# A change to a kernel

A Trainium2 kernel in raw Bass for eight cores. Each change is traced through the code before it is run; then its result is given, and at the end why.

## The inputs

From the reference program:

~~~python
D_MODEL = 1024
BATCH = 1
SEQ = 512
DEPTH = 1
FOX_HEADS = 16
FOX_HEAD_DIM = 64
FOX_WIDTH = FOX_HEADS * FOX_HEAD_DIM
Q_BLOCK = 128
FORGET_BIAS_CENTER = 3.0
GLA_HEADS = 4
GLA_KEY_DIM = D_MODEL // 2
GLA_VAL_DIM = D_MODEL
GLA_HK = GLA_KEY_DIM // GLA_HEADS
GLA_HV = GLA_VAL_DIM // GLA_HEADS
GLA_GATE_RANK = 16
GLA_GATE_NORMALIZER = 16.0
GLA_CHUNK = 64
SPLIT_SIZES = (FOX_WIDTH, FOX_WIDTH, FOX_WIDTH, FOX_HEADS,
               GLA_KEY_DIM, GLA_KEY_DIM, GLA_VAL_DIM, GLA_GATE_RANK, GLA_VAL_DIM,
               D_MODEL, D_MODEL)
IN_COLS = int(sum(SPLIT_SIZES))
SPLIT_POINTS = tuple(int(p) for p in np.cumsum(SPLIT_SIZES)[:-1])
PEER_HEADS = 8
PEER_NKEYS = 128
PEER_N_EXPERTS = PEER_NKEYS * PEER_NKEYS
PEER_QDIM = 256
PEER_HALF = PEER_QDIM // 2
PEER_TOPK = 16
PEER_TOKEN_CHUNK = 128
ALPHA = (2.0 * DEPTH) ** 0.25
BETA = (8.0 * DEPTH) ** -0.25
LN_EPS = 1e-5
RMS_EPS = 1e-6
kernel_name = 'fox_gla_peer_deepnorm_hybrid'
def setup_inputs(seed: int = 0) -> dict:
    key = jax.random.key(seed)
    ks = jax.random.split(key, 20)
    D = D_MODEL
    def nrm(k, shape, scale):
        return jax.random.normal(k, shape, jnp.float32) * scale
    x = nrm(ks[0], (BATCH, SEQ, D), 1.0)
    col_scale = (1.0, 1.0, BETA, 1.0, 1.0, 1.0, BETA, 1.0, 1.0, 1.0, 1.0)
    col_vec = jnp.concatenate([jnp.full((n,), s, jnp.float32) for n, s in zip(SPLIT_SIZES, col_scale)])
    w_in = nrm(ks[1], (DEPTH, D, IN_COLS), D ** -0.5) * col_vec
    b_fgate = FORGET_BIAS_CENTER + nrm(ks[2], (DEPTH, FOX_HEADS), 0.5)
    w_gla_g2 = nrm(ks[3], (DEPTH, GLA_GATE_RANK, GLA_KEY_DIM), GLA_GATE_RANK ** -0.5)
    b_gla_g2 = nrm(ks[4], (DEPTH, GLA_KEY_DIM), 0.1)
    gla_norm_g = 1.0 + nrm(ks[5], (DEPTH, GLA_HV), 0.05)
    w_br_fox = nrm(ks[6], (DEPTH, FOX_WIDTH, D), FOX_WIDTH ** -0.5 * BETA)
    w_br_gla = nrm(ks[7], (DEPTH, GLA_VAL_DIM, D), GLA_VAL_DIM ** -0.5 * BETA)
    w_o = nrm(ks[8], (DEPTH, D, D), D ** -0.5 * BETA)
    ln1_g = 1.0 + nrm(ks[9], (DEPTH, D), 0.05)
    ln1_b = nrm(ks[10], (DEPTH, D), 0.02)
    peer_wq = nrm(ks[11], (DEPTH, D, PEER_HEADS * PEER_QDIM), D ** -0.5)
    peer_subkeys = nrm(ks[12], (DEPTH, PEER_HEADS, 2, PEER_NKEYS, PEER_HALF), PEER_HALF ** -0.5)
    peer_u = nrm(ks[13], (DEPTH, PEER_N_EXPERTS, D), D ** -0.5)
    peer_v = nrm(ks[14], (DEPTH, PEER_N_EXPERTS, D), BETA)
    ln2_g = 1.0 + nrm(ks[15], (DEPTH, D), 0.05)
    ln2_b = nrm(ks[16], (DEPTH, D), 0.02)
    return {'x': x, 'w_in': w_in, 'b_fgate': b_fgate, 'w_gla_g2': w_gla_g2, 'b_gla_g2': b_gla_g2,
            'gla_norm_g': gla_norm_g, 'w_br_fox': w_br_fox, 'w_br_gla': w_br_gla, 'w_o': w_o,
            'ln1_g': ln1_g, 'ln1_b': ln1_b, 'peer_wq': peer_wq, 'peer_subkeys': peer_subkeys,
            'peer_u': peer_u, 'peer_v': peer_v, 'ln2_g': ln2_g, 'ln2_b': ln2_b}
def setup_inputs(seed=0):
    import zlib
    import numpy as np
    out = dict(_drawn_inputs(seed))
    spreads = {}
    factors = {'b_gla_g2': 3.095, 'gla_norm_g': 2.897, 'ln2_b': 2.86}
    for name, (base, spread) in spreads.items():
        noise = np.random.default_rng([zlib.crc32(name.encode()), seed]).standard_normal(out[name].shape)
        drawn = base * np.exp(spread * noise) if base else spread * noise
        out[name] = __import__('jax').numpy.asarray(drawn.astype(out[name].dtype))
    for name, factor in factors.items():
        out[name] = (out[name] * factor).astype(out[name].dtype)
    return out
~~~

## The kernel

This version passes the check below. Parts that the changes do not touch are left out, as marked.

~~~python
from contextlib import ExitStack
import concourse.bass as bass
from concourse import mybir
F32 = mybir.dt.float32
F32R = mybir.dt.float32r
BF16 = mybir.dt.bfloat16
U32 = mybir.dt.uint32
ALU = mybir.AluOpType
ACT = mybir.ActivationFunctionType
AX_X = mybir.AxisListType.X
CORES = 8
P = 128
D = 1024
T = 512
OWN = T // CORES
PAST = T - OWN
TB = T // P
KD = D // P
HALF = 512
COLS = 256
PIECE = KD // 2 * COLS
FOX_HEADS, FOX_DIM = 16, 64
PAIRS = FOX_HEADS // 2
GLA_HEADS, GLA_DK, GLA_DV = 4, 128, 256
SUB = 32
SUBS = OWN // SUB
GATE_NORM = 16.0
RANK = 16
PEER_HEADS, NKEYS, TOPK = 8, 128, 16
HEAD_GROUPS = PEER_HEADS // 2
PICKS = HEAD_GROUPS * TOPK
ALPHA = 2.0 ** 0.25
LN_EPS = 1e-5
RMS_EPS = 1e-6
MASKED = -1e30
LARGEST = 3.0e38
DECAY_CAP = 1e17
KB = 1024
ORDER = [(chunk[:-1], int(chunk[-1])) for chunk in """
    gk0 gq1 fq1 gq0 gk1 fq0 fq2 fk0 fq3 fv0 gog0 gog1 gog2 fk1 gog3 gv0 gv1 fv1 gv2 zg0 gv3 zg1 fk2 zg2 zg3 fk3 bg3
    fv2 bg2 zf0 zf1 bg0 fv3 bg1 zf3 zf2 bf0 bf1 bf2 bf3 wo0 wo1 wo2 wo3 wq0 wq1 wq2 wq3 wq4 wq5 wq6 wq7""".split()]
BY_KEY, BY_ROW, WHOLE = ("gk", "fk"), ("fv",), "wq"
AT = {chunk: n for n, chunk in enumerate(ORDER)}
BY_HALVES = ("bf", "wo")
def pieces():
    order = []
    for name, i in ORDER:
        if name not in BY_HALVES:
            order += [(name, i, 0), (name, i, 1)]
        elif i == 0:
            order += [(name, chunk, half) for half in range(2) for chunk in range(D // COLS)]
    return order
PIECE_ORDER = pieces()
PIECES = len(PIECE_ORDER)
SPLIT_PIECES = 2 * AT[WHOLE, 0]
BEHIND = {
# ... lines 57 to 65 left out
GLA_TURN_BEFORE = 6
EXTRAS = [[(step[:-1], int(step[-1])) for step in BEHIND.get(name + str(i), "").split()] for name, i in ORDER]
def unit_of(name, i, blk=0):
    return (name, 2 * i + blk) if name in BY_KEY + BY_ROW else (name, i if name in ("wo", "wq") else i // 2)
def units():
    begun, first, last = {}, {}, {}
    for n, (name, i, half) in enumerate(PIECE_ORDER):
        for blk in range(2):
            unit = unit_of(name, i, blk)
            begun.setdefault(unit, len(begun))
            first.setdefault(unit, n)
            last[unit] = n
    return begun, first, last
UNIT, FIRST_PIECE, LAST_PIECE = units()
DONE_ORDER = sorted(UNIT, key=lambda unit: (LAST_PIECE[unit], unit[1]))
FOLD_KINDS = ("gog", "zf", "zg", "gv")
GATE_KINDS = ("bf", "bg")
ENDING = [[unit for unit in DONE_ORDER if LAST_PIECE[unit] // 2 == n] for n in range(len(ORDER))]
RING = 4
RAW, MORE_RAW = 6, 4
SPLIT, MORE_SPLIT = 4, 2
RAWS, SPLITS = RAW + MORE_RAW, SPLIT + MORE_SPLIT
GV_END = 2 * AT["gv", 3] + 2
def behind_step(step):
    return 2 * next(n for n, steps in enumerate(EXTRAS) if (step, 0) in steps) + 2
def places(last, count, more):
    held = {s: None for s in range(count)}
    place, before = [], []
    for n in range(last):
        held.update({count + s: GV_END - 1 for s, since in enumerate(more) if since == n})
        s = min(held, key=lambda s: (-1 if held[s] is None else held[s], s))
        place.append(s)
        before.append(held[s])
        held[s] = n
    return place, before
PLACE, BEFORE = places(SPLIT_PIECES + RAWS, RAW,
                       [behind_step("gla_norm") + SPLITS] * 2 + [behind_step("gla_turn") + SPLITS] * 2)
PLACE += range(RAWS, RAWS + PIECES - len(PLACE))
BEFORE += [SPLIT_PIECES - 1] * (PIECES - len(BEFORE))
RAW_KB = [128 + 4 * s for s in range(RAW)] + [192, 104, 84, 88] + [152 + 4 * s for s in range(2 * SPLIT)]
PART, PART_BEFORE = places(SPLIT_PIECES, SPLIT, [GV_END + SPLIT - 1] * MORE_SPLIT)
LEAD = {
    "gq0": 5, "gk1": 0, "fq2": 3, "fk0": 5, "gog0": 5, "gog1": 0, "gog2": 2, "gog3": 6, "gv1": 1, "gv2": 6, "zg0": 5,
    "zg1": 1, "fk2": 5, "zg2": 5, "zg3": 5, "fk3": 6, "bg3": 1, "fv2": 1, "bg2": 6, "zf0": 5, "zf1": 0, "bg0": 6,
    "fv3": 6, "zf3": 6, "zf2": 6, "bf0": 2, "bf2": 3, "bf3": 2, "wo0": 0, "wo1": 2, "wo2": 2, "wo3": 2,
}
SPLIT_AT, done = [], 0
for n, (name, i) in enumerate(ORDER):
    upto = max(done, min(2 * n + 2 + LEAD.get(name + str(i), SPLIT), SPLIT_PIECES))
    SPLIT_AT.append(range(done, upto))
    done = upto
GATHERS = [(group, k) for group in range(HEAD_GROUPS) for k in range(TOPK)]
TILES, TILES_KB, TILE_KB = 14, 64, 8
BATCHES = [(group, first, first + 4) for group in range(HEAD_GROUPS) for first in range(0, TOPK, 4)]
BATCHES[-1:] = [(HEAD_GROUPS - 1, TOPK - 4, TOPK - 2), (HEAD_GROUPS - 1, TOPK - 2, TOPK - 1), (HEAD_GROUPS - 1, TOPK - 1, TOPK)]
MOST = 4
ROUTED_FIRST = 2
ROUTE_BEFORE = {1: 2, 3: 3}
START_WARMING, WARMING = 4, 3
X1_BANK = (7, 5)
WO_BANK = (6, 7, 4, 5)
class Steps:
    def __init__(self, eng, sem):
        self.eng, self.sem, self.total = eng, sem, 0
    def did(self, instruction):
        instruction.then_inc(self.sem, 1)
        self.total += 1
        return self.total
    def then(self, instruction):
        self.did(instruction)
        self.eng.wait_ge(self.sem, self.total)
def decoder_layer(nc, xT, x_rows, x_own, key_bias, w_pieces, w_small, b_fgate, w_g2, b_g2, gla_g, ln1_cols, subkeys,
                  uv_tab, ln2_g, ln2_b, out):
    c8 = nc.dram_tensor("c8_scratch", (FOX_HEADS, T), F32).ap()
    with ExitStack() as ctx:
        ctx.enter_context(nc.allow_non_contiguous_dma(reason="small parameter loads"))
        def sem(name):
            return ctx.enter_context(nc.semaphore(name))
        origin = (nc.sbuf_base + 31) // 32 * 32
        def at(name, shape, dt, kb):
            size = 2 if dt == BF16 else 4
            for n in shape[1:]:
                size *= n
            start = origin + int(kb * KB)
            assert start + size <= 229344, (name, start + size)
            return nc.alloc_sbuf_tensor_at(name, shape, dt, offset=start)
        XRAW = at("xT_raw", [P, KD, T], F32, 0)
        FK = at("fox_kT", [P, PAIRS, T], F32, 0)
        RRAW = at("x_rows_raw", [P, TB, D], F32, 16)
        FV = at("fox_v", [P, TB, D], F32, 16)
        XH = at("xT_hi", [P, KD, T], F32R, 32)
        XL = at("xT_lo", [P, KD, T], F32R, 48)
        RH = at("x_rows_hi", [P, TB, D], F32R, 64)
        RL = at("x_rows_lo", [P, TB, D], F32R, 80)
        pr = [at(f"probs{b}", [P, T], F32, 64 + 2 * b) for b in range(2)]
        PT = [at(f"probsT{b}", [P, TB, P], F32, 68 + 2 * b) for b in range(2)]
        FS = at("foxT_parts", [P, PAIRS, P], F32R, 72)
        ZF = at("fox_gate", [P, D], F32, 76)
        ZG = at("gla_gate", [P, D], F32, 80)
        OG = at("out_gate", [OWN, D], F32, 84)
        GO = at("gla_rows", [OWN, D], F32, 88)
        BR = at("fox_rows_gated", [P, D], F32, 92)
        GK = at("gla_kT", [P, GLA_HEADS, T], F32, 96)
        BS = at("decay_sum", [P, GLA_HEADS, T], F32, 104)
        MG = at("gla_rows_gated", [P, D], F32, 96)
        WR = at("w_o_rows", [P, D], F32, 100)
        gn_row = at("gla_norm_rows", [OWN, GLA_DV], F32, 92)
        squares = at("gla_squares", [OWN, D], F32, 104)
        GS = at("glaT_parts", [P, KD, P], F32R, 108)
# ... lines 175 to 177 left out
        AXS = at("gla_tokens_parts", [P, GLA_HEADS, KD, P], F32R, 112)
        raw = [at(f"piece_raw{s}", [P, PIECE], F32, RAW_KB[s]) for s in range(RAWS)]
        hi = [at(f"piece_hi{s}", [P, PIECE], F32R, 152 + 4 * s if s < SPLIT else 112 + 4 * (s - SPLIT))
              for s in range(SPLITS)]
        lo = [at(f"piece_lo{s}", [P, PIECE], F32R, 168 + 4 * s if s < SPLIT else 120 + 4 * (s - SPLIT))
              for s in range(SPLITS)]
        XS = at("x_own_parts", [P, KD, P], F32R, 184)
        BQ = at("fox_q_blocks", [P, PAIRS, P], F32, 188)
        QR = at("q_rows", [P, D], F32, 192)
        GQR = at("gla_q_rows", [P, HALF], F32, 192)
# ... lines 188 to 197 left out
        ATH = at("gla_scores_hi", [P, TB, COLS], F32R, 96)
        ATL = at("gla_scores_lo", [P, TB, COLS], F32R, 100)
        cb = [at(f"c_rows{b}", [P, T], F32, 196 + 2 * b) for b in range(2)]
        ones = at("ones", [P, T], F32, 196)
        QT = at("q_tilde", [P, GLA_HEADS, OWN], F32, 200)
        QI = at("q_inter", [P, GLA_HEADS, OWN], F32, 201)
        KO = at("k_own", [P, SUBS, GLA_HEADS, OWN], F32, 202)
        fold_tmp = [at(f"fold_lo{b}", [OWN, HALF], F32, 200 + 2 * b) for b in range(2)]
        ident = at("ident", [P, P], F32, 204)
        FF = at("fold", [P, P], F32, 204.5)
        fold_bf = at("fold_bf", [OWN, P], BF16, 205)
        mask_bf = at("mask_bf", [OWN, OWN], BF16, 205.25)
        maskT = at("maskT", [P, OWN], F32, 205.375)
        iota = at("iota", [P, TOPK], F32, 205.625)
        bf_col = at("b_fgate_col", [FOX_HEADS, 1], F32, 205.6875)
        bg_col = at("b_g2_col", [P, GLA_HEADS], F32, 205.71875)
# ... lines 214 to 224 left out
        MS = at("mergedT_parts", [P, KD, P], F32R, 32)
        XN = at("x_own_rows", [P, D], F32, 36)
# ... lines 227 to 232 left out
        XA = at("x1_scaled", [P, HALF], F32, 36)
        Y = at("y", [P, HALF], F32, 38)
        stats2 = at("ln2_stats", [P, 2, 6], F32, 56)
        sk = at("subkeysT", [P, 2 * PEER_HEADS, NKEYS], F32, 0)
        PQ = [at(f"peer_q_rows{b}", [P, HALF], F32, 8 + 2 * b) for b in range(2)]
        qT = [at(f"peer_qT{b}", [P, 2, 2, OWN], F32, 12 + b) for b in range(2)]
        left = at("scores_left", [P, 2, NKEYS], F32, 14)
        cand = at("candidates", [P, TOPK, TOPK], F32, 15)
        cand8 = at("candidates_of_8", [P, 8, 8], F32, 22)
        cleft = at("candidates_left", [P, TOPK * TOPK], F32, 16)
        pick = [at(f"pick{p}", [P, TOPK, TOPK], F32, 17 + p) for p in range(2)]
        top_v = at("top_values", [P, 2, TOPK], F32, 19)
        top_i = at("top_places", [P, 2, TOPK], U32, 19.125)
        top_f = at("top_places_f", [P, 2, TOPK], F32, 19.25)
        best = at("best_values", [P, HEAD_GROUPS, TOPK], F32, 19.375)
        pos = at("best_places", [P, TOPK], U32, 19.625)
        pos_ab = at("best_ab", [P, 2, TOPK], U32, 19.6875)
        pos_f = at("best_ab_f", [P, 2, TOPK], F32, 19.8125)
        exp_ij = at("expert_ij", [P, 2, TOPK], F32, 19.9375)
        expert = at("expert", [P, PICKS], U32, 20.125)
        gate = at("gate", [P, HEAD_GROUPS, TOPK], F32, 20.375)
        gsum = at("gate_sum", [P, HEAD_GROUPS], F32, 20.625)
        dots = at("u_dots", [P, HEAD_GROUPS, TOPK], F32, 20.75)
        coef = at("coefficients", [P, HEAD_GROUPS, TOPK], F32, 21)
        sel = [at(f"select{b}", [P, MOST, OWN], F32, 24 + b) for b in range(2)]
        u_junk = [at(f"u_products{b}", [P, D], F32, (60, 32)[b]) for b in range(2)]
        tiles = [at(f"gathered{s}", [P, 2 * D], F32, TILES_KB + TILE_KB * s) for s in range(TILES)]
        PS = [ctx.enter_context(nc.psum_tensor(f"bank{b}", [P, HALF], F32)) for b in range(8)]
        names = """
            consts_made params_loaded kbias_loaded rows_loaded xh_made xl_made rh_made rl_made xs_made act_step
            dve_step misc_hi misc_lo misc_full misc_copied misc_folded pre_full gg_made ff_ln_made ff_min_made c8_made
            c8_stored g_abs_made g_ln_made g_min_made decay_made hi_made lo_dve lo_pool piece_used past_decay own_diff
            own_exp copied past_keys own_ready gq_full gq_read at_full at0_made ath_made atl_made ax_full axh_made
            axl_made fq_full bq_made s_full sneg_made exp_done p_normed t_full pt_made pv_full foxh_made foxl_made
            fv_made fold_lo fold_done sq_made ssq_var ssq_std gla_normed gates_ready gla_gated gt_full gsh_made
            gsl_made m_made mt_full msh_made msl_made wo_full h1_made z_made late_loaded x1r_full var_made std_made
            x1_made x1t_full sk_loaded qt_full qt_made sc_full sc_read best_made gate_exp idx_made gate_made gelu_made
            sel_made u_used v_used half_stats stats_shared xa_made gn_loaded ln2_loaded ln2_full ln2_made var2_made
            std2_made y_made y_stored x1t_act x1t_dve""".split()
        S = {name: sem(name) for name in names}
        x_loaded = [sem(f"x_loaded{part}") for part in range(4)]
        raw_loaded = [sem(f"raw_loaded{s}") for s in range(max(PLACE) + 1)]
        cb_loaded = [sem(f"cb_loaded{b}") for b in range(2)]
        tile_loaded = [sem(f"tile_loaded{s}") for s in range(TILES)]
        FOLD = {unit: n for n, unit in enumerate(u for u in DONE_ORDER if u[0] in FOLD_KINDS)}
        COPIED = {unit: n for n, unit in enumerate(u for u in DONE_ORDER if u[0] not in FOLD_KINDS + GATE_KINDS + BY_ROW)}
        GATED = {unit: n for n, unit in enumerate(u for u in DONE_ORDER if u[0] in GATE_KINDS)}
        piece_places = raw + wq_more
        def loaded(eng, n):
            earlier = [m for m in range(n) if PLACE[m] == PLACE[n]]
            eng.wait_ge(raw_loaded[PLACE[n]], 16 * (len(earlier) + 1))
        def gathered(eng, n):
            eng.wait_ge(tile_loaded[n % TILES], 16 * (n // TILES + 1))
        def wait_unit(eng, unit):
            eng.wait_ge(S["piece_used"], LAST_PIECE[unit] + 1)
            return PS[UNIT[unit] % RING]
        def wait_read(eng, unit):
            name, i = unit
            if name in FOLD_KINDS:
                eng.wait_ge(S["fold_done"], FOLD[unit] + 1)
            elif name in GATE_KINDS:
                eng.wait_ge(S["m_made"], GATED[unit] + 1)
            elif name in BY_ROW:
                eng.wait_ge(S["fv_made"], i + 1)
            else:
                eng.wait_ge(S["copied"], COPIED[unit] + 1)
        block = ctx.enter_context(nc.Block())
        @block.sync
        def _(sp):
            def after(n):
                if n == 2 * AT["gk", 1] + 1:
                    sp.dma_start(RRAW[:, :, :], x_rows.rearrange("(b p) d -> p b d", p=P)).then_inc(S["rows_loaded"], 16)
                if n == 2 * AT["bf", 3] + 1:
                    sp.wait_ge(S["piece_used"], 2 * AT["fv", 3] + 2)
                    for dst, src in ((XN[0:OWN, :], x_own), (XN[OWN:P, :], x_own), (ln_cols[:, :, :], ln1_cols)):
                        sp.dma_start(dst, src).then_inc(S["late_loaded"], 16)
                    for j, src in enumerate((ln2_g, ln2_b)):
                        sp.dma_start(ln2_rows[:, j, :], src).then_inc(S["ln2_loaded"], 16)
                if n == 2 * AT["wq", 1] + 1:
                    sp.wait_ge(S["s_full"], PAIRS)
                    sp.dma_start(sk[:, :, :], subkeys).then_inc(S["sk_loaded"], 16)
            def load_x(part):
                k = slice(2 * part, 2 * part + 2)
                sp.dma_start(XRAW[:, k, :], xT.rearrange("(k p) t -> p k t", p=P)[:, k, :]).then_inc(x_loaded[part], 16)
            for n in range(PIECES):
                if n == 0:
                    load_x(0)
                elif n == 1:
                    load_x(1)
                    load_x(2)
                elif n == 2:
                    load_x(3)
                    sp.dma_start(w_misc[:, :, :], w_small).then_inc(S["params_loaded"], 16)
                    sp.dma_start(bf_col[:, :], b_fgate).then_inc(S["params_loaded"], 16)
                    sp.dma_start(bg_col[:, :], b_g2).then_inc(S["params_loaded"], 16)
                    sp.dma_start(wg2[:, :], w_g2).then_inc(S["params_loaded"], 16)
                    sp.dma_start(kbias[:, :], key_bias.to_broadcast([FOX_HEADS, T])).then_inc(S["kbias_loaded"], 16)
                if BEFORE[n] is not None:
                    if PLACE[n] >= RAW + 2 and BEFORE[n] == GV_END - 1:
                        sp.wait_ge(S["gt_full"], 1)
                    elif PLACE[n] >= RAW and BEFORE[n] == GV_END - 1:
                        sp.wait_ge(S["sq_made"], GLA_HEADS)
                        sp.wait_ge(S["bq_made"], 3)
                    elif PLACE[n] < RAWS and BEFORE[n] < SPLIT_PIECES:
                        sp.wait_ge(S["lo_dve"], BEFORE[n] + 1)
                        sp.wait_ge(S["lo_pool"], BEFORE[n] + 1)
                    else:
                        sp.wait_ge(S["piece_used"], BEFORE[n] + 1)
                sp.dma_start(piece_places[PLACE[n]][:, :], w_pieces[n, :, :]).then_inc(raw_loaded[PLACE[n]], 16)
                after(n)
            sp.wait_ge(S["y_made"], 1)
            sp.dma_start(out.rearrange("t (h c) -> h t c", h=2), Y[:, :]).then_inc(S["y_stored"], 16)
            sp.wait_ge(S["y_stored"], 16)
        SHARE = 5 * COLS // 2
        CONSTS = 10 + 1 + 3 + 2 + 3
        ONE_MADE = 7
        @block.gpsimd
        def _(pool):
            made = Steps(pool, S["consts_made"])
            made.did(pool.memset(ident[:, :], 0.0))
            made.did(pool.memset(FF[:, :], 0.0))
            made.did(pool.memset(fold_bf[:, :], 0.0))
            made.did(pool.memset(mask_bf[:, :], 0.0))
            made.did(pool.memset(maskT[:, :], 1.0))
            made.did(pool.memset(ones[:, :], 1.0))
            made.did(pool.memset(one_col[:, :], 1.0))
            made.did(pool.memset(eps_col[:, :], LN_EPS))
            made.did(pool.memset(BS[:, :, OWN:OWN + 1], 0.0))
            made.then(pool.memset(ff_sum[:, OWN:OWN + 1], 0.0))
            def diagonal(m, base, cols):
                return pool.affine_select(out=m[:, :], in_=m[:, :], compare_op=ALU.not_equal, fill=1.0, base=base,
                                          pattern=[[-1, cols]], channel_multiplier=1)
            made.did(diagonal(ident, 0, P))
            for base in (0, OWN, -OWN):
                made.then(diagonal(FF, base, P))
            for base in (0, OWN):
                made.then(diagonal(fold_bf, base, P))
            made.did(pool.affine_select(out=mask_bf[:, :], in_=mask_bf[:, :], compare_op=ALU.is_ge, fill=MASKED,
                                        base=0, pattern=[[-1, OWN]], channel_multiplier=1))
            made.did(pool.affine_select(out=maskT[0:OWN, :], in_=maskT[0:OWN, :], compare_op=ALU.is_ge, fill=0.0,
                                        base=0, pattern=[[1, OWN]], channel_multiplier=-1))
            made.did(pool.iota(iota[:, :], pattern=[[1, TOPK]], base=0, channel_multiplier=0,
                               allow_small_or_imprecise_dtypes=True))
            assert made.total == CONSTS
            for n in range(SPLIT_PIECES):
                pool.wait_ge(S["hi_made"], n + 1)
                r, s = raw[PLACE[n]], PART[n]
                pool.tensor_tensor(lo[s][:, SHARE:], r[:, SHARE:], hi[s][:, SHARE:].bitcast(F32), ALU.subtract
                                   ).then_inc(S["lo_pool"], 1)
                if n == 2 * AT["fk", 0]:
                    pool.wait_ge(S["misc_full"], 1)
                    pool.memset(BQ[:, :, :], 0.0).then_inc(S["bq_made"], 1)
            for n, (g, k) in enumerate(GATHERS):
                if n < TILES:
                    here = [RAW_KB.index(kb) for kb in range(TILES_KB + TILE_KB * n, TILES_KB + TILE_KB * (n + 1), 4) if kb in RAW_KB]
                    last = max([m for m in range(PIECES) if PLACE[m] in here] + [SPLIT_PIECES - 1])
                    pool.wait_ge(S["piece_used"], last + 1)
                else:
                    pool.wait_ge(S["v_used"], n - TILES + 1)
                if k == 0 or (g, k) == (0, 8):
                    pool.wait_ge(S["idx_made"], 1 if (g, k) == (0, 0) else g + 2)
                place = expert[:, g * TOPK + k:g * TOPK + k + 1]
                pool.indirect_dma_start(out=tiles[n % TILES][:, :], out_offset=None, in_=uv_tab,
                                        in_offset=bass.IndirectOffsetOnAxis(ap=place, axis=0)
                                        ).then_inc(tile_loaded[n % TILES], 16)
        @block.scalar
        def _(act):
            steps = Steps(act, S["act_step"])
            def round_piece(n):
                loaded(act, n)
                if PART_BEFORE[n] is not None:
                    act.wait_ge(S["piece_used"], PART_BEFORE[n] + 1)
                act.activation(hi[PART[n]][:, :], raw[PLACE[n]][:, :], ACT.Copy).then_inc(S["hi_made"], 1)
            act.wait_ge(S["consts_made"], ONE_MADE)
            act.activation(spare[:, :], one_col[:, :], ACT.Copy)
            for k in range(KD):
                act.wait_ge(x_loaded[k // 2], 16)
                act.activation(XH[:, k, :], XRAW[:, k, :], ACT.Copy).then_inc(S["xh_made"], 1)
                if k == 1:
                    round_piece(0)
                if k == 5:
                    round_piece(1)
            round_piece(2)
# ... lines 416 to 420 left out
            def load_c(u):
                for e in range(2):
                    act.dma_start(cb[u % 2][e * OWN:(e + 1) * OWN, :], c8[2 * u + e:2 * u + e + 1, :].to_broadcast([OWN, T])
                                  ).then_inc(cb_loaded[u % 2], 16)
            def evacuate(name, i):
# ... lines 426 to 446 left out
                elif name in FOLD_KINDS:
# ... lines 448 to 452 left out
                    act.activation(fold_tmp[f % 2][:, :], bank[OWN:P, :], ACT.Copy,
                                   scale=GLA_DK ** -0.5 if name == "gv" else 1.0).then_inc(S["fold_lo"], 1)
            def extra(name, i):
                if name == "misc":
# ... lines 457 to 519 left out
                elif name == "values":
                    act.wait_ge(S["pv_full"], i + 1)
                    for e in range(2):
                        r = slice(e * OWN, (e + 1) * OWN)
                        ins = act.activation(FS[r, i, 0:OWN], PS[6 + i % 2][r, r], ACT.Copy)
                    ins.then_inc(S["foxh_made"], 1)
                elif name == "gla_norm":
                    act.dma_start(gn_row[:, :], gla_g.to_broadcast([OWN, GLA_DV])).then_inc(S["gn_loaded"], 16)
# ... lines 528 to 570 left out
            def behind(chunk):
                for unit in ENDING[chunk]:
                    evacuate(*unit)
                for e in EXTRAS[chunk]:
                    extra(*e)
# ... lines 576 to 580 left out
            def gate_exp(g):
                act.wait_ge(S["best_made"], g + 1)
                act.activation(gate[:, g, :], gate[:, g, :], ACT.Exp, accum_out=gsum[:, g:g + 1]
                               ).then_inc(S["gate_exp"], 1)
# ... lines 585 to 589 left out
            for b, (g, first, end) in enumerate(BATCHES):
                if b in ROUTE_BEFORE:
                    gate_exp(ROUTE_BEFORE[b])
                act.wait_ge(S["u_used"], g * TOPK + end)
                act.activation(coef[:, g, first:end], dots[:, g, first:end], ACT.Gelu).then_inc(S["gelu_made"], 1)
            act.wait_ge(S["gelu_made"], len(BATCHES))
            act.activation(spare[:, :], one_col[:, :], ACT.Sqrt)
            act.wait_ge(S["half_stats"], 1)
# ... lines 598 to 601 left out
        def _(pe):
            BY_NUMBER = {n: unit for unit, n in UNIT.items()}
            def unit_bank(unit, piece):
                n = UNIT[unit]
                if n >= RING and FIRST_PIECE[unit] == piece:
                    wait_read(pe, BY_NUMBER[n - RING])
                return PS[n % RING]
            def by_key(n, name, i, half):
                s = PART[n]
                for blk in range(2):
                    bank = unit_bank((name, 2 * i + blk), n)
                    for kk in range(4):
                        k, c = 4 * half + kk, slice(kk * COLS + blk * P, kk * COLS + (blk + 1) * P)
                        for part, (w, x) in enumerate(((hi, XH), (hi, XL), (lo, XH))):
                            mm = pe.matmul(bank[:, :], w[s][:, c], x[:, k, :], start=(k == 0 and part == 0),
                                           stop=(k == KD - 1 and part == 2))
                mm.then_inc(S["piece_used"], 1)
# ... lines 619 to 648 left out
            OPERAND = {"gq": XS, "fq": XS, "gog": XS, "zf": XS, "zg": XS, "bf": FS, "bg": GS, "wo": MS}
# ... lines 650 to 675 left out
            READY = {"gq": ("xs_made", 2), "gv": ("axl_made", TB), "bf": ("foxl_made", PAIRS // 2), "bg": ("gsl_made", 1)}
# ... lines 677 to 831 left out
            for n in range(PIECES):
# ... lines 833 to 852 left out
                elif name == WHOLE:
                    own_whole(n, name, i, half)
                else:
                    own(n, name, i, half)
                if n % 2:
                    for e in EXTRAS[n // 2]:
                        extra(*e)
            for n in range(len(UNIT) - RING, len(UNIT)):
                wait_read(pe, BY_NUMBER[n])
            pe.wait_ge(S["ln2_loaded"], 32)
            for j in range(2):
                for half in range(2):
                    mm = pe.matmul(PS[1 + j][half * OWN:(half + 1) * OWN, :], maskT[0:1, :],
                                   ln2_rows[0:1, j, half * HALF:(half + 1) * HALF], start=True, stop=True)
                mm.then_inc(S["ln2_full"], 1)
            pe.wait_ge(S["xa_made"], 2)
            pe.matmul(PS[0][:, :], ident[:, :], XA[:, :], start=True, stop=False, skip_group_check=True)
            for b, (g, first, end) in enumerate(BATCHES):
                pe.wait_ge(S["sel_made"], b + 1)
                for k in range(first, end):
                    n = g * TOPK + k
                    gathered(pe, n)
                    for half in range(2):
                        mm = pe.matmul(PS[0][half * OWN:(half + 1) * OWN, :], sel[b % 2][:, k - first, :],
                                       tiles[n % TILES][:, D + half * HALF:D + (half + 1) * HALF], start=False,
                                       stop=n == len(GATHERS) - 1, skip_group_check=True)
                    mm.then_inc(S["v_used"], 1)
        @block.vector
        def _(dve):
            steps = Steps(dve, S["dve_step"])
            def rest(n):
                dve.wait_ge(S["hi_made"], n + 1)
                s = PART[n]
                dve.tensor_tensor(lo[s][:, 0:SHARE], raw[PLACE[n]][:, 0:SHARE], hi[s][:, 0:SHARE].bitcast(F32), ALU.subtract
                                  ).then_inc(S["lo_dve"], 1)
            for k in range(KD):
                dve.wait_ge(S["xh_made"], k + 1)
                dve.tensor_tensor(XL[:, k, :], XRAW[:, k, :], XH[:, k, :].bitcast(F32), ALU.subtract
                                  ).then_inc(S["xl_made"], 1)
                if k in (1, 5):
# ... lines 893 to 897 left out
            def add_parts(unit, dst, scale=1.0):
                f = FOLD[unit]
                bank = wait_unit(dve, unit)
                dve.wait_ge(S["fold_lo"], f + 1)
                dve.scalar_tensor_tensor(out=dst, in0=bank[0:OWN, :], scalar=scale, in1=fold_tmp[f % 2][:, :], op0=ALU.mult,
                                         op1=ALU.add).then_inc(S["fold_done"], 1)
                dve.wait_ge(S["fold_done"], f + 1)
            def evacuate(name, i):
                c = slice(i * HALF, (i + 1) * HALF)
                if name == "fv":
                    bank = wait_unit(dve, (name, i))
# ... lines 909 to 917 left out
                elif name in GATE_KINDS:
                    bank = wait_unit(dve, (name, i))
                    dve.wait_ge(S["gates_ready"], {"bg": 2, "bf": 3}[name])
                    rows, z = {"bg": (MG, ZG), "bf": (BR, ZF)}[name]
                    dve.tensor_tensor(rows[:, c], bank[:, :], z[:, c], ALU.mult).then_inc(S["m_made"], 1)
            def extra(name, i):
                if name == "misc_fold":
# ... lines 925 to 937 left out
                    dve.scalar_tensor_tensor(out=ff_sum[:, OWN:], in0=ff_sum[:, OWN:], scalar=float(FOX_DIM) ** 0.5,
                                             in1=kbias[:, OWN:], op0=ALU.mult, op1=ALU.add).then_inc(S["c8_made"], 1)
                elif name == "pre":
                    for h in range(GLA_HEADS):
# ... lines 942 to 961 left out
                elif name == "gla_decay":
# ... lines 963 to 973 left out
                    dve.wait_ge(S["own_exp"], 1)
                    dve.tensor_tensor(QI[:, :, :], QI[:, :, :], q, ALU.mult).then_inc(S["own_ready"], 1)
                    dve.wait_ge(S["own_exp"], 3)
                    dve.scalar_tensor_tensor(out=QT[:, :, :], in0=QT[:, :, :], scalar=DECAY_CAP, in1=q, op0=ALU.min,
                                             op1=ALU.mult).then_inc(S["gq_read"], 1)
                    for h in range(GLA_HEADS):
                        wait_read(dve, ("gk", h))
                    for a in range(SUBS):
                        ins = dve.scalar_tensor_tensor(out=KO[:, a, :, :], in0=KO[:, a, :, :], scalar=DECAY_CAP,
                                                       in1=GK[:, :, 0:OWN], op0=ALU.min, op1=ALU.mult)
                    ins.then_inc(S["own_ready"], 1)
                    dve.wait_ge(S["past_decay"], 1)
                    dve.tensor_tensor(BS[:, :, OWN:], BS[:, :, OWN:], GK[:, :, OWN:], ALU.mult).then_inc(S["past_keys"], 1)
                elif name == "gla_scores":
                    dve.wait_ge(S["at_full"], 1)
# ... lines 989 to 1017 left out
                elif name == "exp":
                    b = i % 2
                    dve.wait_ge(S["exp_done"], i + 1)
                    steps.then(dve.reciprocal(rinv[b][:, :], rsum[b][:, :]))
                    dve.tensor_scalar(pr[b][:, :], pr[b][:, :], rinv[b][:, 0:1], None, ALU.mult).then_inc(S["p_normed"], 1)
                elif name == "values":
                    dve.wait_ge(S["foxh_made"], i + 1)
                    for e in range(2):
                        r = slice(e * OWN, (e + 1) * OWN)
                        ins = dve.tensor_tensor(FS[r, i, OWN:P], PS[6 + i % 2][r, r], FS[r, i, 0:OWN].bitcast(F32), ALU.subtract)
                    ins.then_inc(S["foxl_made"], 1)
                elif name == "gla_norm":
                    dve.wait_ge(S["sq_made"], GLA_HEADS)
                    dve.tensor_scalar(ssq[:, :], ssq[:, :], 1.0 / GLA_DV, RMS_EPS, ALU.mult, ALU.add).then_inc(S["ssq_var"], 1)
                    dve.wait_ge(S["ssq_std"], 1)
                    steps.then(dve.reciprocal(ssq[:, :], ssq[:, :]))
                    dve.wait_ge(S["gn_loaded"], 16)
                    for h in range(GLA_HEADS):
                        c = slice(h * GLA_DV, (h + 1) * GLA_DV)
                        dve.scalar_tensor_tensor(out=GO[:, c], in0=GO[:, c], scalar=ssq[:, h:h + 1], in1=gn_row[:, :],
                                                 op0=ALU.mult, op1=ALU.mult).then_inc(S["gla_normed"], 1)
                elif name == "gates" and i == 0:
                    dve.wait_ge(S["gla_normed"], GLA_HEADS)
                    dve.wait_ge(S["gates_ready"], 1)
                    dve.tensor_tensor(GO[:, :], GO[:, :], OG[:, :], ALU.mult).then_inc(S["gla_gated"], 1)
                elif name == "gla_turn":
                    dve.wait_ge(S["gsh_made"], 1)
# ... lines 1045 to 1051 left out
                elif name == "wo_fold":
# ... lines 1053 to 1055 left out
                    dve.scalar_tensor_tensor(out=H1[:, c], in0=XN[:, c], scalar=ALPHA, in1=PS[WO_BANK[i]][:, 0:COLS],
                                             op0=ALU.mult, op1=ALU.add).then_inc(S["h1_made"], 1)
                    dve.wait_ge(S["h1_made"], i + 1)
                    steps.did(dve.bn_stats(stats[:, i, :], H1[:, c]))
                elif name == "x1":
                    moments(stats, "var_made", "std_made")
                    for half in range(2):
                        c = slice(half * HALF, (half + 1) * HALF)
                        dve.tensor_scalar(X1[:, c], H1[:, c], mv[:, 0:1], rstd[:, 0:1], ALU.subtract, ALU.mult
                                          ).then_inc(S["z_made"], 1)
                    dve.wait_ge(S["x1t_full"], 2)
                    for k in range(KD // 2, KD):
                        kk = k - KD // 2
                        dve.tensor_scalar(X1T[:, k, :], PS[5][:, kk * OWN:(kk + 1) * OWN], ln_cols[:, 0, k:k + 1],
                                          ln_cols[:, 1, k:k + 1], ALU.mult, ALU.add).then_inc(S["x1t_dve"], 1)
                elif name == "peer_scores" and i < ROUTED_FIRST:
                    route(i)
            def moments(parts, var_sem, std_sem):
                dve.wait_ge(S["dve_step"], steps.total)
                dve.bn_aggr(mv[:, :], parts[:, :, :].rearrange("p a s -> p (a s)")).then_inc(S[var_sem], 1)
                dve.wait_ge(S[std_sem], 1)
                steps.then(dve.reciprocal(rstd[:, :], rstd[:, :]))
            def route(g):
                sc = [PS[4 + g % 2][:, a * NKEYS:(a + 1) * NKEYS] for a in range(2)]
                c = cand[:, :, :].rearrange("p a b -> p (a b)")
                bv = best[:, g, :]
                def done(step):
                    dve.wait_ge(S["dve_step"], step)
                def decode(first, last, wide):
                    k, keys = slice(first, last), slice(0, wide)
                    shape = [P, last - first, wide]
                    done(steps.total)
                    dve.tensor_scalar(pos_ab[:, 0, k], pos[:, k], wide.bit_length() - 1, None, ALU.logical_shift_right)
                    steps.then(dve.tensor_scalar(pos_ab[:, 1, k], pos[:, k], wide - 1, None, ALU.bitwise_and))
                    steps.then(dve.tensor_copy(pos_f[:, :, k], pos_ab[:, :, k]))
                    marked = [steps.did(dve.tensor_tensor(
                        pick[a][:, k, keys], pos_f[:, a, k].unsqueeze(2).to_broadcast(shape),
                        iota[:, keys].unsqueeze(1).to_broadcast(shape), ALU.is_equal)) for a in range(2)]
                    picked = []
                    for a in range(2):
                        done(marked[a])
                        picked.append(steps.did(dve.tensor_tensor(pick[a][:, k, keys], pick[a][:, k, keys],
                                                                  top_f[:, a, keys].unsqueeze(1).to_broadcast(shape), ALU.mult)))
                    for a in range(2):
                        done(picked[a])
                        ins = dve.tensor_reduce(exp_ij[:, a, k], pick[a][:, k, keys], AX_X, ALU.add)
                    steps.then(ins)
                    dve.scalar_tensor_tensor(out=expert[:, g * TOPK + first:g * TOPK + last], in0=exp_ij[:, 0, k],
                                             scalar=float(NKEYS), in1=exp_ij[:, 1, k], op0=ALU.mult, op1=ALU.add
                                             ).then_inc(S["idx_made"], 1)
                def pair(wide):
                    shape = [P, wide, wide]
                    return steps.did(dve.tensor_tensor(
                        cand[:, 0:wide, 0:wide] if wide == TOPK else cand8[:, :, :],
                        top_v[:, 0, 0:wide].unsqueeze(2).to_broadcast(shape),
                        top_v[:, 1, 0:wide].unsqueeze(1).to_broadcast(shape), ALU.add))
                dve.wait_ge(S["sc_full"], g + 1)
                found = [steps.did(dve.max(top_v[:, a, 0:8], sc[a])) for a in range(2)]
                done(found[0])
                dve.max_index(top_i[:, 0, 0:8], top_v[:, 0, 0:8], sc[0])
                done(found[1])
                if g == 0:
                    paired = pair(8)
                    placed = steps.did(dve.max_index(top_i[:, 1, 0:8], top_v[:, 1, 0:8], sc[1]))
                    c8 = cand8[:, :, :].rearrange("p a b -> p (a b)")
                    done(paired)
# ... lines 1122 to 1126 left out
                    decode(0, 8, 8)
                else:
                    steps.did(dve.max_index(top_i[:, 1, 0:8], top_v[:, 1, 0:8], sc[1]))
                for a in range(2):
                    ins = dve.match_replace(left[:, a, :], top_v[:, a, 0:8], sc[a], -LARGEST)
                ins.then_inc(S["sc_read"], 1)
                dve.wait_ge(S["sc_read"], g + 1)
                for a in range(2):
                    ins = dve.max(top_v[:, a, 8:16], left[:, a, :])
                steps.then(ins)
                paired = pair(TOPK)
                for a in range(2):
                    ins = dve.max_index(top_i[:, a, 8:16], top_v[:, a, 8:16], left[:, a, :])
                placed = steps.did(ins)
                done(paired)
                found = steps.did(dve.max(bv[:, 0:8], c))
# ... lines 1143 to 1150 left out
                decode(8 if g == 0 else 0, TOPK, TOPK)
                dve.tensor_scalar(gate[:, g, :], bv, bv[:, 0:1], None, ALU.subtract).then_inc(S["best_made"], 1)
            def behind(chunk):
                name, i = ORDER[chunk]
                if (name, i) == ("fv", 0):
                    dve.wait_ge(S["rl_made"], TB)
                for unit in ENDING[chunk]:
                    evacuate(*unit)
                for e in EXTRAS[chunk]:
                    extra(*e)
# ... lines 1161 to 1165 left out
            def normalise(g):
                dve.wait_ge(S["gate_exp"], g + 1)
                steps.then(dve.reciprocal(gsum[:, g:g + 1], gsum[:, g:g + 1]))
                dve.tensor_scalar(gate[:, g, :], gate[:, g, :], gsum[:, g:g + 1], None, ALU.mult).then_inc(S["gate_made"], 1)
            def weigh(b):
                g, first, end = BATCHES[b]
# ... lines 1172 to 1182 left out
                if b >= 2:
                    before = BATCHES[b - 2]
                    dve.wait_ge(S["v_used"], before[0] * TOPK + before[2])
                shape = [P, end - first, OWN]
                dve.tensor_tensor(sel[b % 2][:, 0:end - first, :], coef[:, g, first:end].unsqueeze(2).to_broadcast(shape),
                                  FF[:, 0:OWN].unsqueeze(1).to_broadcast(shape), ALU.mult).then_inc(S["sel_made"], 1)
            for g in range(ROUTED_FIRST):
                normalise(g)
            dve.wait_ge(S["x1_made"], 2)
            for half in range(2):
                r, c = slice(half * OWN, (half + 1) * OWN), slice(half * HALF, (half + 1) * HALF)
                dve.tensor_scalar(XA[r, :], X1[r, c], ALPHA, None, ALU.mult).then_inc(S["xa_made"], 1)
            for b in range(len(BATCHES)):
                if b in ROUTE_BEFORE:
                    route(ROUTE_BEFORE[b])
                    normalise(ROUTE_BEFORE[b])
                weigh(b)
            dve.wait_ge(S["v_used"], len(GATHERS))
            dve.bn_stats(stats2[:, 0, :], PS[0][:, :]).then_inc(S["half_stats"], 1)
            dve.wait_ge(S["half_stats"], 1)
# ... lines 1203 to 1208 left out
            dve.scalar_tensor_tensor(out=Y[:, :], in0=Y[:, :], scalar=rstd[:, :], in1=lb2[:, :], op0=ALU.mult,
                                     op1=ALU.add).then_inc(S["y_made"], 1)
def kernel(**inputs):
    import numpy as np
    import concourse.bacc as bacc
    from concourse.bass_utils import run_bass_kernel_spmd as run
    def arr(name):
        return np.asarray(inputs[name])[0]
# ... lines 1217 to 1251 left out
    args = [nc.dram_tensor(f"in_{name}", a.shape, mybir.dt.from_np(a.dtype), kind="ExternalInput").ap()
            for name, a in per_core[0].items()]
    out = nc.dram_tensor("out_0", (OWN, D), F32, kind="ExternalOutput").ap()
# ... lines 1255 to 1258 left out
~~~

## The check

Each version is built for the chip and then run in the instruction-level simulator with its race detector on. The run must end, and the outputs must be finite and agree with the reference within bounds. A version can fail by a data race, a semaphore race, a deadlock, NaN or inf, wrong values, a read of memory that it has not written, or a refusal by the build. The simulator fills memory that was never written with NaN and refuses most reads of bytes that still belong to an earlier tile.

## Change 1, to the kernel above

~~~diff
--- before.py
+++ after.py
@@ -117,7 +117,7 @@
 GATHERS = [(group, k) for group in range(HEAD_GROUPS) for k in range(TOPK)]
 TILES, TILES_KB, TILE_KB = 14, 64, 8
 BATCHES = [(group, first, first + 4) for group in range(HEAD_GROUPS) for first in range(0, TOPK, 4)]
-BATCHES[-1:] = [(HEAD_GROUPS - 1, TOPK - 4, TOPK - 2), (HEAD_GROUPS - 1, TOPK - 2, TOPK - 1), (HEAD_GROUPS - 1, TOPK - 1, TOPK)]
+APART = len(GATHERS) - 4
 MOST = 4
 ROUTED_FIRST = 2
 ROUTE_BEFORE = {1: 2, 3: 3}
@@ -137,6 +137,7 @@
 def decoder_layer(nc, xT, x_rows, x_own, key_bias, w_pieces, w_small, b_fgate, w_g2, b_g2, gla_g, ln1_cols, subkeys,
                   uv_tab, ln2_g, ln2_b, out):
     c8 = nc.dram_tensor("c8_scratch", (FOX_HEADS, T), F32).ap()
+    uv_rows = uv_tab.rearrange("e (h d) -> (e h) d", h=2)
     with ExitStack() as ctx:
         ctx.enter_context(nc.allow_non_contiguous_dma(reason="small parameter loads"))
         def sem(name):
@@ -250,6 +251,8 @@
         pos_f = at("best_ab_f", [P, 2, TOPK], F32, 19.8125)
         exp_ij = at("expert_ij", [P, 2, TOPK], F32, 19.9375)
         expert = at("expert", [P, PICKS], U32, 20.125)
+        twice = at("expert_ij_twice", [P, 2, len(GATHERS) - APART], F32, 26)
+        row_of = at("row_of_u_and_v", [P, 2, len(GATHERS) - APART], U32, 26.125)
         gate = at("gate", [P, HEAD_GROUPS, TOPK], F32, 20.375)
         gsum = at("gate_sum", [P, HEAD_GROUPS], F32, 20.625)
         dots = at("u_dots", [P, HEAD_GROUPS, TOPK], F32, 20.75)
@@ -283,6 +286,8 @@
             eng.wait_ge(raw_loaded[PLACE[n]], 16 * (len(earlier) + 1))
         def gathered(eng, n):
             eng.wait_ge(tile_loaded[n % TILES], 16 * (n // TILES + 1))
+        def gathered_v(eng, n):
+            eng.wait_ge(tile_loaded[n % TILES], 16 * (n // TILES + (2 if n >= APART else 1)))
         def wait_unit(eng, unit):
             eng.wait_ge(S["piece_used"], LAST_PIECE[unit] + 1)
             return PS[UNIT[unit] % RING]
@@ -392,8 +397,17 @@
                 if k == 0 or (g, k) == (0, 8):
                     pool.wait_ge(S["idx_made"], 1 if (g, k) == (0, 0) else g + 2)
                 place = expert[:, g * TOPK + k:g * TOPK + k + 1]
-                pool.indirect_dma_start(out=tiles[n % TILES][:, :], out_offset=None, in_=uv_tab,
-                                        in_offset=bass.IndirectOffsetOnAxis(ap=place, axis=0)
+                if n < APART:
+                    pool.indirect_dma_start(out=tiles[n % TILES][:, :], out_offset=None, in_=uv_tab,
+                                            in_offset=bass.IndirectOffsetOnAxis(ap=place, axis=0)
+                                            ).then_inc(tile_loaded[n % TILES], 16)
+                else:
+                    pool.indirect_dma_start(out=tiles[n % TILES][:, 0:D], out_offset=None, in_=uv_rows,
+                                            in_offset=bass.IndirectOffsetOnAxis(ap=row_of[:, 0, n - APART:n - APART + 1], axis=0)
+                                            ).then_inc(tile_loaded[n % TILES], 16)
+            for n in range(APART, len(GATHERS)):
+                pool.indirect_dma_start(out=tiles[n % TILES][:, D:], out_offset=None, in_=uv_rows,
+                                        in_offset=bass.IndirectOffsetOnAxis(ap=row_of[:, 1, n - APART:n - APART + 1], axis=0)
                                         ).then_inc(tile_loaded[n % TILES], 16)
         @block.scalar
         def _(act):
@@ -871,7 +885,7 @@
                 pe.wait_ge(S["sel_made"], b + 1)
                 for k in range(first, end):
                     n = g * TOPK + k
-                    gathered(pe, n)
+                    gathered_v(pe, n)
                     for half in range(2):
                         mm = pe.matmul(PS[0][half * OWN:(half + 1) * OWN, :], sel[b % 2][:, k - first, :],
                                        tiles[n % TILES][:, D + half * HALF:D + (half + 1) * HALF], start=False,
@@ -1100,6 +1114,14 @@
                         done(picked[a])
                         ins = dve.tensor_reduce(exp_ij[:, a, k], pick[a][:, k, keys], AX_X, ALU.add)
                     steps.then(ins)
+                    if g == HEAD_GROUPS - 1:
+                        ends = slice(TOPK - (len(GATHERS) - APART), TOPK)
+                        for h in range(2):
+                            ins = dve.tensor_scalar(twice[:, h, :], exp_ij[:, 1, ends], 2.0, float(h), ALU.mult, ALU.add)
+                        steps.then(ins)
+                        for h in range(2):
+                            dve.scalar_tensor_tensor(out=row_of[:, h, :], in0=exp_ij[:, 0, ends], scalar=2.0 * NKEYS,
+                                                     in1=twice[:, h, :], op0=ALU.mult, op1=ALU.add)
                     dve.scalar_tensor_tensor(out=expert[:, g * TOPK + first:g * TOPK + last], in0=exp_ij[:, 0, k],
                                              scalar=float(NKEYS), in1=exp_ij[:, 1, k], op0=ALU.mult, op1=ALU.add
                                              ).then_inc(S["idx_made"], 1)
~~~

### Trace

1. The diff, hunk by hunk.
- `BATCHES[-1:] = ...` is removed and `APART = len(GATHERS) - 4` is added. The last batch returns to (3, 12, 16).
- `uv_rows` is a DRAM view of `uv_tab` with each row cut in two.
- `twice` (F32) and `row_of` (U32) are new buffers at 26 and 26.125 KB, each [P, 2, 4].
- `gathered_v` is a second wait on `tile_loaded`, one increment of 16 higher for n >= APART.
- The Pool gather loop fetches whole rows for n < 60 and the u half for n = 60..63. A new loop then fetches the v halves of 60..63.
- The PE loop at the end calls `gathered_v` in place of `gathered`.
- `decode` for g = 3 writes `twice` and `row_of` before `expert`.

2. Batch counts. `BATCHES` starts as 4 groups times 4, which is 16 entries, and entry 15 is (3, 12, 16). Formerly it had 18 entries. ScalarE runs `for b, ... in enumerate(BATCHES)` and waits for `gelu_made` at `len(BATCHES)`, now 16, after 16 increments. DVE makes 16 `sel_made` increments and PE waits for b + 1, up to 16. At b = 15 the reuse of `sel[1]` waits for the end of batch 13, (3, 4, 8): 48 + 8 = 56 `v_used`. A slice of four fits `MOST = 4`. The counts agree.

3. Row arithmetic. `uv_tab` has rows of 2D = 2048 floats, as the gather into [P, 2 * D] shows. In the view "(e h) d" expert e has u at row 2e and v at row 2e + 1. With e = 128i + j, `twice` = 2j + h and `row_of` = 256i + 2j + h. For i = j = 127, h = 1 the sum is 32512 + 254 + 1 = 32767, the last row and exact in fp32. The F32 to U32 output has the same form as `expert`. These values are right.

4. Does `row_of` cover the right experts? g = 3 calls `decode(0, 16, 16)` once, because only g = 0 calls it twice. `ends` = slice(12, 16), and gathers 60..63 have k = 12..15. `row_of[:, 0, n - APART:...]` takes columns 0..3, so they match.

5. Are the new DVE steps ordered? The reductions into `exp_ij` end in `steps.then(ins)`. The two `tensor_scalar` instructions write `twice[:, 0]` and `twice[:, 1]`, and `steps.then(ins)` waits for the second. The Trainium skill's page on PSUM calls the VectorE queue strict FIFO, so the first has finished as well. The two writes of `row_of` precede the `expert` instruction on that queue, and that one raises `idx_made`. All operands lie in SBUF from partition 0, so the two-input quadrant hazard does not arise.

6. Does Pool wait for `row_of`? At (3, 0), n = 48, it executes `pool.wait_ge(S["idx_made"], 1 if ... else g + 2)`, that is 5. The increments are 2 from g = 0 and one each from g = 1, 2, 3, so the fifth is the `expert` of g = 3. n = 60 comes later on Pool. The FIFO argument of step 5 puts `row_of` before that increment, which closes the unwritten-read question.

7. Space at 26 KB. `sel[1]` starts at 25 KB and holds 4 * 64 * 4 = 1024 bytes, ending at 26 KB. `twice` takes 32 bytes per partition, and `row_of` starts 128 bytes on. RRAW and FV (16..32 KB) once held this place; the route of g = 3 comes after both uses. Buffers among the omitted declarations could lie there; the printed lines do not show one.

8. Slot reuse. n = 60 uses slot 60 % 14 = 4, previously used by n = 46. Pool waits for `v_used` >= 60 - 14 + 1 = 47, so PE has finished with tile 46. n = 63 uses slot 7, waits for 50, and its predecessor was 49. The v loop has no wait of its own but follows all four of these on Pool. Its destination `[:, D:]` is disjoint from `[:, 0:D]`, so no overwrite occurs. The destination and source rows are each D long.

9. Semaphore values on slot 4. Gathers 4, 18, 32, 46 bring `tile_loaded[4]` to 64. The u gather of 60 adds 16, giving 80, and the v gather adds 16, giving 96. `gathered_v(pe, 60)` waits for 16 * (4 + 2) = 96, the total of both, so PE sees a complete tile. For n = 59, slot 3, the value is 16 * 5 = 80 from one gather at that turn, so it is untouched.

10. What does the u reader wait for? `gathered` is kept unchanged, giving 16 * (60 // 14 + 1) = 80. Its caller for the u products lies in the omitted lines of `weigh`. The new helper is named for v and is substituted only on PE, and `gathered`'s former PE use is gone. A u consumer still calling it waits for 80 while the final total is 96. Can the v gather supply part of those 80?

11. Pool issues u60, u61, u62, u63, then v60, v61, v62, v63. No Pool wait stands between u60 and v60: the `v_used` waits 48..50 for u61..u63 concern older tiles, and the second loop has none. Both transfers on slot 4 can be in flight with the semaphore starting at 64. Sixteen DMA engines each post a +1 per transfer. With ten from u60 and six from v60 the value is 80 and DVE proceeds while six engines of u60 have not landed.

12. Does a queue order rescue this? The Trainium skill's page on DMA states that two DMAs in flight sharing one semaphore let an intermediate wait pass early, and that issuing on the same queue or engine is no substitute for a wait. Within one SDMA engine the semaphore write follows that engine's earlier writes, but across the 16 engines nothing orders them. The suspicion stands: the wait at 80 is met by increments of two different DMAs. The same holds for slots 5, 6 and 7.

13. Do other shared semaphores behave likewise? `ln2_loaded` takes two DMAs and PE waits for 32, the total. `x_loaded` has one semaphore per part. `raw_loaded` reuses a place only behind a consumer wait. Slot 4 differs, because the value 80 is an intermediate count of two outstanding transfers.

14. Weighing. Arithmetic, batches, slot reuse and the index handoff close. The fault is the u wait at 80 on `tile_loaded[4..7]`, with the v gather issued unwaited on the same semaphore. It is independent of values and follows from the missing order, so a race detector should name it as a wait that different increments can meet. A resulting early read of the u half is the same fault's second face. The reservation is that the u wait itself lies in omitted `weigh` lines. The forecast is a semaphore race.

Verdict before the run: it fails with a semaphore race (chance of passing: 14 in 100).

### Result

The version failed with a semaphore race.

~~~text
SemaphoreRace: DVE (I-4848) waits for semaphore $233 tile_loaded4 >= 80, which can be met by Pool (I-989) (incremented it to 80) and also by Pool (I-1004) (incremented it to 96): on hardware the wait may pass after either.
~~~

## Trying a fix

Steps 10 and 11 found this: DVE's `tile_loaded4 >= 80` is the u wait, Pool's I-989 the u gather of n = 60, I-1004 its v gather. Slots 5 to 7 share it. The v halves need semaphores of their own, which leaves both gathers in flight.

~~~diff
--- before.py
+++ after.py
@@ -278,4 +278,5 @@
         cb_loaded = [sem(f"cb_loaded{b}") for b in range(2)]
         tile_loaded = [sem(f"tile_loaded{s}") for s in range(TILES)]
+        v_loaded = [sem(f"v_loaded{s}") for s in range(len(GATHERS) - APART)]
         FOLD = {unit: n for n, unit in enumerate(u for u in DONE_ORDER if u[0] in FOLD_KINDS)}
         COPIED = {unit: n for n, unit in enumerate(u for u in DONE_ORDER if u[0] not in FOLD_KINDS + GATE_KINDS + BY_ROW)}
@@ -288,5 +289,8 @@
             eng.wait_ge(tile_loaded[n % TILES], 16 * (n // TILES + 1))
         def gathered_v(eng, n):
-            eng.wait_ge(tile_loaded[n % TILES], 16 * (n // TILES + (2 if n >= APART else 1)))
+            if n < APART:
+                gathered(eng, n)
+            else:
+                eng.wait_ge(v_loaded[n - APART], 16)
         def wait_unit(eng, unit):
             eng.wait_ge(S["piece_used"], LAST_PIECE[unit] + 1)
@@ -409,5 +413,5 @@
                 pool.indirect_dma_start(out=tiles[n % TILES][:, D:], out_offset=None, in_=uv_rows,
                                         in_offset=bass.IndirectOffsetOnAxis(ap=row_of[:, 1, n - APART:n - APART + 1], axis=0)
-                                        ).then_inc(tile_loaded[n % TILES], 16)
+                                        ).then_inc(v_loaded[n - APART], 16)
         @block.scalar
         def _(act):
~~~

Each `tile_loaded[4..7]` now ends at 80 with the u gather alone, and each `v_loaded` gets one gather and one wait for its full 16. PE reads only `[:, D:]` of those tiles, so it needs no u count. The new risk is four more semaphores: `tile_loaded4` is already $233, yet if numbers ascend the last is about $246, under 256. Buffers in left-out lines near 26 KB remain a smaller doubt. Chance of passing: 86 in 100.

The patched version passed the check.

The run confirms that counts of their own for the v halves clear the reported race and that no second fault shows in the simulator; the patched version was not run on a chip. The patch cures the fault and keeps u and v gathers of one tile in flight together, so nothing of the change is given up. The four added semaphores fit the build. The printed lines show no other place to mend.

## Why change 1 failed

The deciding rule is in the Trainium skill's page on DMA: a transfer's engines post their increments separately, so two DMAs in flight on one semaphore can fill an intermediate count before the first has landed. A chip could read stale u values (not run). Before the change one whole-row gather filled each tile, and `v_used` held back the next gather into the slot.

The trace in hindsight. The forecast was right. Steps 9 to 12 decided it: slot 4 stands at 64, reaches 80 and 96, and v60 has no wait. Step 2's counts hold: four groups times four give 16, and the removed `BATCHES[-1:] = [...]` had swapped one entry for three, which gave 18. Step 6's 5 `idx_made` and step 8's 47 and 50 also recount. Steps 10 and 14 rested on the unprinted u wait; the message settles it as DVE at 80. Step 7 left open whether an unprinted buffer lies at 26 KB; the patched version keeps that placement and met no complaint.

To carry over. When one gather is split into two with different consumers, check every wait on the semaphore they share. A wait for the total of both is safe. A wait for the first transfer's count alone is safe only where the second's increments are ordered after that wait or after the first's increments; where neither holds, add such an order or give each transfer its own semaphore.
